# A change to a kernel

A Trainium2 kernel in raw Bass. Each change is traced through the code before it is run; then its result is given, and at the end why.

## The inputs

From the reference program:

~~~python
D_MODEL = 1024
BATCH = 1
SEQ = 256
DEPTH = 2
N_MIXERS = 4
HEAD_DIM = 64
N_HEADS = D_MODEL // HEAD_DIM
ROPE_THETA = 10000.0
RMS_EPS = 1e-6
NEG_INF = -1e30
ATTN_QBLOCK = 128
MOBA_BLOCK = 256
MOBA_TOPK = 3
MOBA_QCHUNK = 32
MLA_HEADS = N_HEADS
MLA_Q_LORA = 3 * D_MODEL // 8
MLA_KV_LORA = D_MODEL // 4
MLA_NOPE = HEAD_DIM
MLA_ROPE = HEAD_DIM // 2
MLA_V = HEAD_DIM
DIL_GROUPS = ((128, 1), (512, 4), (2048, 16))
DIL_HEADS = N_HEADS
DIL_BLOCK = 128
SB_HEADS = N_HEADS
SB_QBLOCK = 128
D_FF = ((8 * D_MODEL // 3 + 255) // 256) * 256
CONV_WIDTH = 3
CHUNK = 64
N_MIXERS_2 = 2
POOL_WINDOWS = (2, 4, 8, 16)
POOL_GROUPS = len(POOL_WINDOWS)
POOL_GW = D_MODEL // POOL_GROUPS
N_HEADS_2 = 16
HEAD_DIM_2 = D_MODEL // N_HEADS_2
LEFT_CHUNKS = 8
BAND_CHUNKS = LEFT_CHUNKS + 1
BAND = BAND_CHUNKS * CHUNK
REL_CLIP = 256
D_FF_2 = 2816
CONV_W = 3
N_A = (DEPTH + 1) // 2
N_B = DEPTH // 2
EPS = 1e-6
_drawn_inputs = setup_inputs
def setup_inputs(seed=0):
    out = dict(first_inputs(seed))
    for name, value in second_inputs(seed + 1).items():
        if name != "x":
            out[name + "_2"] = value
    return out
def setup_inputs(seed=0):
    import zlib
    import numpy as np
    out = dict(_drawn_inputs(seed))
    spreads = {}
    factors = {'norm_mix': 4.531,
     'b_q_norm': 8.0,
     'b_kv_norm': 8.0,
     'ffn_conv_b': 3.134,
     'mix_norm_2': 3.622,
     'ffn_norm_2': 3.356,
     'pool_b_2': 2.757,
     'attn_q_norm_2': 8.0,
     'attn_k_norm_2': 8.0,
     'attn_rel_bias_2': 5.712,
     'ffn_conv_b_2': 4.837}
    for name, (base, spread) in spreads.items():
        noise = np.random.default_rng([zlib.crc32(name.encode()), seed]).standard_normal(out[name].shape)
        drawn = base * np.exp(spread * noise) if base else spread * noise
        out[name] = jnp.asarray(drawn.astype(out[name].dtype))
    for name, factor in factors.items():
        out[name] = (out[name] * factor).astype(out[name].dtype)
    return out
~~~

## The kernel

This version passes the check below. Parts that the changes do not touch are left out, as marked.

~~~python
from contextlib import ExitStack
import numpy as np
import concourse.bass as bass
from concourse import mybir
F32 = mybir.dt.float32
F32R = mybir.dt.float32r
I32 = mybir.dt.int32
ALU = mybir.AluOpType
ACT = mybir.ActivationFunctionType
AX_X = mybir.AxisListType.X
S, D, KD = 256, 1024, 8
NF = 22
# ... lines 13 to 30 left out
A, F0, B, F1, POOL, F2, DD, F3 = range(8)
# ... lines 32 to 78 left out
def build(nc, dram, out):
    plan, first = unit_plan()
    N_UNITS = len(plan)
    with ExitStack() as ctx:
        def sb(name, shape, dt=F32, stack=ctx):
            return stack.enter_context(nc.sbuf_tensor(name, shape, dt))
        def off_line(name):
            sb(f"pad_{name}", [128, 8])
        def sem(name):
            return ctx.enter_context(nc.semaphore(name))
# ... lines 89 to 105 left out
        s_nat, s_ev, s_cp, s_vv = sem("s_nat"), sem("s_ev"), sem("s_cp"), sem("s_vv")
        s_turn, s_te, s_tk = sem("s_turn"), sem("s_te"), sem("s_tk")
        s_sc, s_msk, s_exp, s_nrm = sem("s_sc"), sem("s_msk"), sem("s_exp"), sem("s_nrm")
        s_tp, s_pt, s_av, s_oh, s_ol = sem("s_tp"), sem("s_pt"), sem("s_av"), sem("s_oh"), sem("s_ol")
# ... lines 110 to 113 left out
        s_kr, s_krr, s_krt, s_qr, s_rope, s_qrt, s_qre = (
# ... lines 115 to 144 left out
        wins = sb("wins", [128, NG, 384], F32, ffn_mem)
        ffn_mem.close()
        att_mem = ExitStack()
# ... lines 148 to 154 stand in the diff
        qT = [sb(f"qT{i}", [128, 2, S], F32, two) for i in range(2)]
        kT = [sb(f"kT{i}", [128, 2, S], F32, two) for i in range(2)]
        bm = [sb(f"bm{i}", [128, 4, 384], F32, two) for i in range(2)]
# ... lines 158 to 168 left out
        att_mem.close()
# ... lines 170 to 173 left out
        two_banks = [ctx.enter_context(nc.psum_tensor(f"banks{i}", [128, 2, 512], F32)) for i in range(2)]
        bank = [two_banks[i // 2][:, i % 2, :] for i in range(4)]
        SB = ctx.enter_context(nc.psum_tensor("SB", [128, 2, 512], F32))
        TB = ctx.enter_context(nc.psum_tensor("TB", [128, 2, 512], F32))
# ... lines 178 to 182 left out
        ident = cst("ident")
# ... lines 184 to 191 left out
        FLIP = [0, 0, 0, 0, 0, 0, 1, 1]
        def bk(s, i):
            return bank[(2 * FLIP[s] + i) % 4]
        def ffn_banks(s, i):
            b0, b1 = two_banks[FLIP[s]], two_banks[1 - FLIP[s]]
            return (TB, b0, b1, SB)[i % 4] if s == F2 else (b0, b1, TB, SB)[i % 4]
        def out_banks(c):
            return (SB, TB)[c - 2]
# ... lines 200 to 208 left out
        def gain_of(s, k):
            if s == POOL:
                return gg[:, k:k + 1]
            if s == A:
                return gx[:, k:k + 1]
            name, i = {F0: ("norm_ffn", 0), B: ("norm_mix_1", 0), F1: ("norm_ffn", 8),
                       F2: ("ffn_norm_2", 0), DD: ("mix_norm_2", 8), F3: ("ffn_norm_2", 8)}[s]
            return vcol(name, i + k)
# ... lines 217 to 223 stand in the diff
        def n_x(s, k):
            return 8 * s + k + 1
        def n_res(s, c):
# ... lines 227 to 230 left out
        MIX = {A: 0, B: 1, DD: 2}
        ROW = {F0: 1, F1: 2, POOL: 3, F2: 4, F3: 5}
        FOLD = {B: 1, DD: 4}
        COL = {A: 1, B: 2, POOL: 3, DD: 4}
        def n_ff(s, i):
            return 11 * LAYER[s] + i + 1
        def n_pair(s, j):
            return 8 * MIX[s] + j + 1
        def n_kh(g, h):
            return 2 * g + h + 1
        def n_te(s, g, part):
            return 8 * (0 if s == A else 1) + 2 * g + (2 - part)
        def n_h0(s, i):
            return 6 * (0 if s == A else 1) + i + 1
        def n_turn(s, i):
            return {A: 0, DD: 8}[s] + i + 1
        def n_vv(s, p, h):
            return {A: 0, DD: 4}[s] + 2 * p + h + 1
        def slot_bank(s, i, h):
            return bk(s, 2 * (i % 2) + h)
        def turn_bank(s, g, q):
            return TB[:, q, :] if g == 0 else slot_bank(s, KQ_SLOT[g], q)
# ... lines 253 to 259 stand in the diff
                e.wait_ge(s_lo, n - RAW + 1)
                e.dma_start(raw[n % RAW][:, 0:nk * w], dram[name][i]).then_inc(s_raw[n % RAW], 16)
            def load_bias(g):
                src, dst = dram["bias"][g], bm[g % 2]
                if g == 0:
                    e.wait_ge(s_used, first[DD])
                elif g >= 2:
                    e.wait_ge(s_msk, n_pair(DD, 2 * (g - 2) + 1))
# ... lines 268 to 270 left out
            BIAS_AT = [first[DD] + 6, first[DD] + 7, first[DD] + 13, first[DD] + 16]
            def load_quarter(n, q):
                at = slice(512 * q, 512 * q + 512)
                e.dma_start(raw[n][:, at], dram["a_first"][n, q]).then_inc(s_first[n][q], 16)
# ... lines 275 to 285 left out
            for n in range(RAW, N_UNITS):
# ... lines 287 to 290 left out
                if n == first[F1] + 6:
                    e.wait_ge(s_used, first[F1])
                    e.wait_ge(s_res, n_res(B, 3))
# ... lines 294 to 305 left out
        def tensor_program(e):
# ... lines 307 to 371 left out
            def norm_sums(s):
# ... lines 373 to 379 left out
                else:
                    e.wait_ge(s_add, n_add(s, 3))
                    token_sums(ssum, SB[:, 0, :]).then_inc(s_sum, 1)
# ... lines 383 to 449 left out
                        last.then_inc(s_used, 1)
                        n += 1
                        k0 += nk
# ... lines 453 to 478 stand in the diff
                        e.wait_ge(s_ve, 2)
                        e.wait_ge(s_qne, 2)
                    else:
                        e.wait_ge(s_ol, n_pair(s, j - 1))
                    if j == 4:
                        e.wait_ge(s_ve, 4)
# ... lines 485 to 495 stand in the diff
                        col = slice((2 * j + a) * 64, (2 * j + a) * 64 + 64)
                        last = e.matmul(b[o, q * 128:(q + 1) * 128], vv[:, h, col], pt[:, a, c * 128:(c + 1) * 128],
                                        start=(h == 0), stop=(c != 1), skip_group_check=True)
                last.then_inc(s_av, 1)
            def project_01(s, u, ks):
                for k in ks:
                    if k == 0:
                        weights_here(u + 1)
                        e.wait_ge(s_te, n_te(s, 3, 0))
                    e.wait_ge(s_ol, n_pair(s, k))
                    for c in range(2):
                        last = across(u + c, bk(s, c), k, ox, k, k == 0, k == KD - 1)
                        if k == KD - 1:
                            last.then_inc(s_used, 1)
# ... lines 510 to 516 stand in the diff
                    last.then_inc(s_used, 1)
            def heads_mixer(s):
                u = first[s]
                def warm_up():
                    e.wait_ge(s_ones, 1)
                    for i in range(9):
                        e.matmul(SB[:, 1, 0:128], ones[:, :], ones[:, :], start=True, stop=True,
                                 skip_group_check=True)
                def high(i, h, k):
                    wh, _ = unit(u + 2 * i + k // 4)
                    sl = slice(h * 128, (h + 1) * 128)
# ... lines 528 to 530 left out
                def low(i, h, k):
                    _, wl = unit(u + 2 * i + k // 4)
                    sl = slice(h * 128, (h + 1) * 128)
                    return e.matmul(slot_bank(s, i, h)[:, :], xx[:, k, 0, sl], wl[:, k % 4, :], start=False,
                                    stop=k == KD - 1, skip_group_check=True)
                def both_halves(i):
                    for k in range(KD):
                        n = u + 2 * i + k // 4
                        by_quarters = s == A and n < RAW
                        if i == 1 and k == (2 if s == A else 0):
# ... lines 541 to 545 left out
                        elif k % 4 == 0:
# ... lines 547 to 551 left out
                        elif k % 4 == 0:
# ... lines 553 to 559 left out
                def quarter(i, h, part):
                    n = u + 2 * i + part
                    if h == 0:
                        high_here(n)
                    if part == 0:
                        if i == 2:
                            e.wait_ge(s_nat if s == A else s_cp, n_kh(0, h))
                        elif i == 3:
# ... lines 568 to 575 stand in the diff
                        weights_here(n)
                    for k in range(4 * part, 4 * part + 4):
                        last = low(i, h, k)
                    if h == 1:
                        last.then_inc(s_used, 1)
                    elif part == 1:
                        last.then_inc(s_h0, 1)
                def turn_over(g):
                    if s == A:
                        e.wait_ge(s_nat, n_kh(g, 1))
# ... lines 586 to 589 left out
                    for q in range(2):
                        b = turn_bank(s, g, q)
                        if s == DD and q == 1 and g >= 2:
                            e.wait_ge(s_ol, n_pair(s, 2 * g - 3))
                        for c in range(2):
                            at = q * 256 + c * 128
                            for h in range(2):
                                last = e.transpose(b[:, c * 256 + h * 128:c * 256 + (h + 1) * 128],
                                                   nkq[:, h, at:at + 128], ident)
                        last.then_inc(s_turn, 1)
                def pair_scores(j):
                    g, c = j // 2, j % 2
                    if c == 0:
                        e.wait_ge(s_te, n_te(s, g, 0))
                    scores(s, j, [(qT[g % 2][64 * a:64 * a + 64, c, :], kT[g % 2][64 * a:64 * a + 64, c, :])
                                  for a in range(2)])
                def rows(*ks):
                    project_01(s, u + 12, ks)
                if s == A:
# ... lines 609 to 611 left out
                quarter(2, 0, 0)
                if s == A:
                    quarter(2, 0, 1)
# ... lines 615 to 720 stand in the diff
                u = first[B]
                def latent_half(i, h):
                    n = u + i
                    w = plan[n][3]
                    b = bk(s, 2 * (i // 2) + h)
                    wh, wl = unit(n)
                    sl = slice(h * 128, (h + 1) * 128)
# ... lines 728 to 739 left out
                    elif i % 2:
                        last.then_inc(s_lin, 1)
                LT = [TB[:, 0, 0:256], TB[:, 1, 0:256], SB[:, 1, 0:256]]
                def turn_latent(t, c):
# ... lines 744 to 749 left out
                    for h in range(2):
                        last = e.transpose(LT[t % 3][:, h * 128:(h + 1) * 128], cc[:, h, c * 128:(c + 1) * 128], ident)
# ... lines 752 to 809 left out
                def turn_query_rope():
                    e.wait_ge(s_rope, 2)
                    for b in range(4):
                        for h in range(2):
                            at = (b % 2) * 256 + h * 128
# ... lines 815 to 817 left out
                def group_scores(g):
# ... lines 819 to 822 left out
                    e.wait_ge(s_qre, g // 2 + 1)
                    blocks = ((0, 128, 128), (128, 256, 256))
                    for j in (2 * g, 2 * g + 1):
                        if g:
                            e.wait_ge(s_msk, n_pair(s, j - 2))
# ... lines 828 to 838 left out
                def rows(c, *ks):
                    for k in ks:
                        if k == 0:
                            weights_here(u + 10 + c)
                            e.wait_ge(*((s_qne, 4) if c == 0 else (s_msk, n_pair(s, 7))))
                        e.wait_ge(s_ol, n_pair(s, k))
                        last = across(u + 10 + c, out_bank(s, c), k, ox, k, k == 0, k == KD - 1)
                        if k == KD - 1:
                            last.then_inc(s_used, 1)
# ... lines 848 to 961 left out
        def scalar_program(e):
# ... lines 963 to 966 left out
            def hi(n):
                if n >= N_UNITS:
                    return
                _, _, nk, w = plan[n]
                e.wait_ge(s_raw[n % RAW], 16 * (n // RAW))
                if n >= RING:
                    e.wait_ge(s_used, n - RING + 1)
                e.activation(whi[n % RING][:, 0:nk * w], raw[n % RAW][:, 0:nk * w], ACT.Copy).then_inc(s_hi, 1)
            def split_x(s, k):
                e.activation(xx[:, k, 0, :], xT[:, k, :], ACT.Copy, scale=gain_of(s, k)).then_inc(s_xh, 1)
# ... lines 977 to 1027 left out
            def high_sums(s):
                e.wait_ge(s_fs, LAYER[s] + 1)
                e.activation(sx[:, 0, :], ssum[:, 0, :], ACT.Copy).then_inc(s_sh, 1)
            def ffn(s, func):
# ... lines 1032 to 1035 left out
                def finish(i):
                    e.wait_ge(s_hb, n_ff(s, i))
                    e.activation(hx[:, 2 * i:2 * i + 2, 0, :], hb[:, :, :], ACT.Copy).then_inc(s_hh, 1)
                for i in range(11):
                    g, ct = gp[i % 2], cts[i % 2]
                    e.wait_ge(s_used, u + 2 * i + 1)
                    e.activation(g[:, :, 2:S + 2], ffn_banks(s, 2 * i)[:, :, 256:512], ACT.Copy).then_inc(s_gl, 1)
# ... lines 1043 to 1050 left out
                    e.activation(ubs[i % 2][:, :, :], ffn_banks(s, 2 * i + 1)[:, :, 256:512], ACT.Copy).then_inc(s_ul, 1)
# ... lines 1052 to 1055 left out
                def halves(c):
                    m = 1 if c == 3 else 2
                    e.activation(rtmp[:, 0:m, :], ffn_banks(s, 2 + c)[:, 0:m, 256:512], ACT.Copy).then_inc(s_rl, 1)
# ... lines 1059 to 1074 left out
            def exp_table():
                e.activation(small[:, 0, 8:9], ident[:, 0:1], ACT.Exp)
            def exponentials(s, j):
                sc, low, lsum = scs[j % 4], stat(1, j), stat(2, j)
                e.wait_ge(s_msk, n_pair(s, j))
                for a in range(2):
                    for h, sl in HALVES:
                        last = e.activation(sc[:, a, sl], sc[:, a, sl], ACT.Exp, scale=-1.0,
                                            bias=low[:, 2 * h + a:2 * h + a + 1],
                                            accum_out=lsum[:, 2 * h + a:2 * h + a + 1])
# ... lines 1085 to 1096 stand in the diff
                    split_x(s + 1, 2 * c)
                    split_x(s + 1, 2 * c + 1)
                hi(u + 5)
# ... lines 1100 to 1111 left out
            def heads_mixer(s):
# ... lines 1113 to 1118 left out
                def natural(g, h):
                    half_here(KQ_SLOT[g], h)
                    e.wait_ge(s_rc, COL[s])
                    if g:
                        e.wait_ge(s_turn, n_turn(s, 2 * g - 1))
                    e.activation(nkq[:, h, :], slot_bank(s, KQ_SLOT[g], h)[:, :], ACT.Copy,
                                 scale=rcol[:, h:h + 1]).then_inc(s_cp, 1)
                    e.wait_ge(s_cp, n_kh(g, h))
                    if g:
                        e.wait_ge(s_hsq, g)
                    e.activation(hsq[:, h, :], nkq[:, h, :], ACT.Square).then_inc(s_ac, 1)
                def value(p, h):
                    half_here(V_SLOT[p], h)
                    e.wait_ge(s_rc, COL[s])
                    e.activation(vv[:, h, p * 512:(p + 1) * 512], slot_bank(s, V_SLOT[p], h)[:, :], ACT.Copy,
                                 scale=rcol[:, h:h + 1]).then_inc(s_vv, 1)
                def turned_over(g):
                    for part, t in ((1, kT), (0, qT)):
                        dst = t[g % 2]
                        e.wait_ge(s_turn, n_turn(s, 2 * g + 1 - part))
                        if g >= 2:
                            e.wait_ge(s_sc, n_pair(s, 2 * (g - 2) + 1))
                        kw = {"scale": (small[:, 10, 0:1] if part == 0 else vcol("k_norm", 0))} if s == DD else {}
                        e.activation(dst[:, :, :].rearrange("p c s -> p (c s)"),
                                     turn_bank(s, g, 1 - part)[:, :], ACT.Copy, **kw).then_inc(s_te, 1)
                if s == A:
                    hi(u + 5)
                    value(0, 0)
                    value(0, 1)
                    hi(u + 6)
                    turned_over(0)
# ... lines 1150 to 1191 stand in the diff
                    natural(0, 0)
                    natural(0, 1)
                    hi(u + 5)
                    hi(u + 6)
                    value(0, 0)
                    value(0, 1)
                    hi(u + 7)
                    turned_over(0)
# ... lines 1200 to 1246 stand in the diff
                u = first[B]
                junk = scs[0]
                def squares_kv(h):
# ... lines 1250 to 1254 left out
                    e.activation(junk[:, h, 0:256], bk(s, h)[:, 0:256], ACT.Square, scale=rcol[:, h:h + 1],
                                 accum_out=tcol[:, 2 + h:3 + h]).then_inc(s_lsq, 1)
                def squares_q(h):
# ... lines 1258 to 1261 left out
                    e.activation(scs[1][:, h, 0:384], bk(s, 2 + h)[:, 0:384], ACT.Square, scale=rcol[:, h:h + 1],
                                 accum_out=tcol[:, h:h + 1]).then_inc(s_lsq, 1)
                def latents_kv():
                    for h in range(2):
                        e.activation(krn[:, h, :], bk(s, h)[:, 256:288], ACT.Copy,
                                     scale=rcol[:, h:h + 1]).then_inc(s_kr, 1)
                    e.wait_ge(s_ly, 1)
                    for h in range(2):
                        e.activation(cc[:, h, 384:640], bk(s, h)[:, 0:256], ACT.Copy,
                                     scale=ly[:, 2 + h:3 + h]).then_inc(s_cc, 1)
                def latents_q():
                    e.wait_ge(s_ly, 2)
                    for h in range(2):
                        e.activation(cc[:, h, 0:384], bk(s, 2 + h)[:, 0:384], ACT.Copy,
                                     scale=ly[:, h:h + 1]).then_inc(s_cc, 1)
                LT = [TB[:, 0, 0:256], TB[:, 1, 0:256], SB[:, 1, 0:256]]
                def latent_hi(t, c):
                    gain = vcol("b_q_norm", c) if c < 3 else vcol("b_kv_norm", c - 3)
                    e.wait_ge(s_lt, t + 1)
                    e.activation(ox[:, 3 + c, 0, :], LT[t % 3], ACT.Copy, scale=gain).then_inc(s_ch, 1)
                def key_rope():
                    e.wait_ge(s_lt, 3)
                    e.activation(krt[:, :], LT[2], ACT.Copy).then_inc(s_krt, 1)
                def keys(b):
# ... lines 1286 to 1289 left out
                    e.activation(kn[:, 2 * b:2 * b + 2, :].rearrange("p c s -> p (c s)"), bk(s, b % 2)[:, :],
                                 ACT.Copy).then_inc(s_kne, 1)
                def value_block(h, c):
# ... lines 1293 to 1296 left out
                    e.activation(vv[:, h, c * 512:(c + 1) * 512], bk(s, 2 + (h if c == 0 else 0))[:, :],
                                 ACT.Copy).then_inc(s_ve, 1)
                def queries(b):
# ... lines 1300 to 1303 left out
                    e.activation(qn[:, 2 * b:2 * b + 2, :].rearrange("p c s -> p (c s)"),
                                 bk(s, (2, 3, 2, 2)[b])[:, :], ACT.Copy).then_inc(s_qne, 1)
                def query_rope(q):
                    e.wait_ge(s_qrt, q + 1)
                    e.activation(qr[:, 2 * q:2 * q + 2, :].rearrange("p c s -> p (c s)"), TB[:, q, :],
                                 ACT.Copy).then_inc(s_qre, 1)
# ... lines 1310 to 1414 left out
            def hi_quarter(n, q):
                at = slice(512 * q, 512 * q + 512)
# ... lines 1417 to 1442 left out
        def vector_program(e):
# ... lines 1444 to 1449 left out
            def lo(n):
                if n >= N_UNITS:
                    return
                _, _, nk, w = plan[n]
                e.wait_ge(s_hi, n + 1)
                e.tensor_tensor(wlo[n % RING][:, 0:nk * w], raw[n % RAW][:, 0:nk * w],
                                whi[n % RING][:, 0:nk * w].bitcast(F32), ALU.subtract).then_inc(s_lo, 1)
            def split_x(s, k):
                e.wait_ge(s_xh, n_x(s, k))
                e.scalar_tensor_tensor(out=xx[:, k, 1, :], in0=xT[:, k, :], scalar=gain_of(s, k),
                                       in1=xx[:, k, 0, :].bitcast(F32), op0=ALU.mult,
                                       op1=ALU.subtract).then_inc(s_xl, 1)
# ... lines 1462 to 1497 left out
            def low_sums(s):
                e.wait_ge(s_sh, LAYER[s] + 1)
                e.tensor_tensor(sx[:, 1, :], ssum[:, 0, :], sx[:, 0, :].bitcast(F32), ALU.subtract).then_inc(s_hs, 1)
            def norm_spread(s):
                e.wait_ge(s_sum, s + 1)
                v = rtmp[:, 0, :]
                e.tensor_scalar(v, SB[:, 0, 0:256], 1.0 / D, EPS, ALU.mult, ALU.add).then_inc(s_sr, 1)
# ... lines 1505 to 1512 left out
            def norm_row(s, q):
                e.wait_ge(s_row, 1)
                e.tensor_copy(rb[:, :], TB[:, q, 0:256]).then_inc(s_rb, 1)
# ... lines 1516 to 1561 left out
            def ffn(s):
# ... lines 1563 to 1577 left out
                def low(i):
                    e.wait_ge(s_hh, n_ff(s, i))
                    e.tensor_tensor(hx[:, 2 * i:2 * i + 2, 1, :], hb[:, :, :],
                                    hx[:, 2 * i:2 * i + 2, 0, :].bitcast(F32), ALU.subtract).then_inc(s_hl, 1)
# ... lines 1582 to 1643 left out
            def shifted(s, j, scale, mask):
                sc, low = scs[j % 4], stat(1, j)
                e.wait_ge(s_sc, n_pair(s, j))
                if j >= 4:
                    e.wait_ge(s_tp, n_pair(s, j - 4))
                for a in range(2):
                    for h, sl in HALVES:
                        last = e.tensor_tensor_reduce(sc[:, a, sl], score_banks(s, j)[:, a, sl], mask[:, a, sl], -scale, 3e38, ALU.add,
                                                      ALU.min, low[:, 2 * h + a:2 * h + a + 1])
                last.then_inc(s_msk, 1)
            def normalize(s, j):
                sc, lsum, linv = scs[j % 4], stat(2, j), stat(3, j)
                e.wait_ge(s_exp, n_pair(s, j))
                kept(e.reciprocal(linv, lsum))
                after_own()
                for a in range(2):
                    for h, sl in HALVES:
                        last = e.tensor_scalar(sc[:, a, sl], sc[:, a, sl], linv[:, 2 * h + a:2 * h + a + 1], None,
                                               ALU.mult)
                last.then_inc(s_nrm, 1)
            def output_lo(s, j):
# ... lines 1665 to 1670 stand in the diff
                lo(u + 5)
                split_x(s + 1, 0)
                split_x(s + 1, 1)
# ... lines 1674 to 1688 left out
            def heads_mixer(s):
                u = first[s]
                def begin():
                    if s == A:
                        lo(u + 3)
                    norm_col(s)
                    if s == A:
# ... lines 1696 to 1703 left out
                def rotated(g, h):
# ... lines 1705 to 1716 left out
                    if g or h:
                        e.wait_ge(s_nat, n_kh(g, h) - 1)
# ... lines 1719 to 1721 left out
                    e.wait_ge(s_ev, n_kh(g, h))
                    e.tensor_tensor(nkq[:, h, :], nkq[:, h, :], tm, ALU.add).then_inc(s_nat, 1)
                def normed(g):
                    ss, vs, ys, tt = (small[:, q, :] for q in (7, 8, 9, 11))
                    e.wait_ge(s_ac, 2 * g + 2)
                    e.tensor_reduce(ss, hsq[:, :, :].rearrange("p t (h d) -> p (t h) d", d=64), AX_X,
                                    ALU.add).then_inc(s_hsq, 1)
                    e.wait_ge(s_hsq, g + 1)
                    kept(e.tensor_scalar(vs, ss, 1.0 / 64, EPS, ALU.mult, ALU.add))
                    kept(rsqrt(vs, ys, tt))
                    after_own()
                    n16 = nkq[:, :, :].rearrange("p t (h d) -> p (t h) d", d=64)
                    e.tensor_tensor(n16, n16, ys.unsqueeze(2).to_broadcast([128, 16, 64]), ALU.mult).then_inc(s_ng, 1)
                def pair(j):
                    g, c = j // 2, j % 2
                    if s == A:
                        shifted(s, j, 0.125, mask0)
                    else:
                        if c == 0:
                            e.wait_ge(s_bm, 1)
                            e.wait_ge(s_bias, 48 * (g + 1))
                        shifted(s, j, 1.0, bm[g % 2][:, 2 * c:2 * c + 2, :])
                begin()
                if s == A:
                    rotated(0, 0)
                    lo(u + 4)
                    lo(u + 5)
# ... lines 1749 to 1793 stand in the diff
                    normed(0)
# ... lines 1795 to 1836 stand in the diff
                u = first[B]
                def latent_norm(part):
                    at = slice(2 * part, 2 * part + 2)
                    e.wait_ge(s_lsq, 4 - 2 * part)
                    kept(e.tensor_scalar(lv[:, at], tcol[:, at], 1.0 / (256 if part else 384), EPS, ALU.mult, ALU.add))
                    kept(rsqrt(lv[:, at], lt[:, at], rt))
                    after_own()
                    e.tensor_tensor(ly[:, at], lt[:, at], rcol, ALU.mult).then_inc(s_ly, 1)
                LT = [TB[:, 0, 0:256], TB[:, 1, 0:256], SB[:, 1, 0:256]]
                def latent_lo(t, c):
                    gain = vcol("b_q_norm", c) if c < 3 else vcol("b_kv_norm", c - 3)
                    e.wait_ge(s_ch, t + 1 if t < 2 else t)
                    e.scalar_tensor_tensor(out=ox[:, 3 + c, 1, :], in0=LT[t % 3], scalar=gain,
                                           in1=ox[:, 3 + c, 0, :].bitcast(F32), op0=ALU.mult,
                                           op1=ALU.subtract).then_inc(s_cl, 1)
# ... lines 1852 to 1863 left out
                def query_rope(h):
                    ps = bk(s, h)[:, :].rearrange("p (h d) -> p h d", d=32)
# ... lines 1866 to 1878 left out
                def pair(j):
                    shifted(s, j, 96 ** -0.5, mask0)
# ... lines 1881 to 1935 left out
            def pool_mixer():
# ... lines 1937 to 1950 left out
                def normed(*chunks):
                    for k in chunks:
                        kept(e.scalar_tensor_tensor(out=xT[:, k, :], in0=xT[:, k, :], scalar=vcol("norm_final", k),
                                                    in1=rb[:, :], op0=ALU.mult, op1=ALU.mult))
# ... lines 1955 to 1984 left out
            def lo_quarter(n, q):
                at = slice(512 * q, 512 * q + 512)
# ... lines 1987 to 1990 left out
                e.tensor_tensor(wlo[n][:, at], raw[n][:, at], whi[n][:, at].bitcast(F32),
                                ALU.subtract).then_inc(s_lo if q == 3 else s_lq, 1)
# ... lines 1993 to 2008 left out
        def gpsimd_program(e):
            e.wait_ge(s_used, first[DD])
# ... lines 2011 to 2047 left out
def constants():
# ... lines 2049 to 2057 left out
    k0, k1 = np.arange(128)[None, :], np.arange(256)[None, :]
# ... lines 2059 to 2064 left out
    both = []
# ... lines 2066 to 2068 left out
    return np.ascontiguousarray(np.stack(both, 1), dtype=np.float32)
# ... lines 2070 to 2110 left out
        for c, (k0, k1) in enumerate(((0, 1024), (1024, 2048), (2048, 2816))):
# ... lines 2112 to 2123 left out
~~~

## The check

Each version is built for the chip and then run in the instruction-level simulator with its race detector on. The run must end, and the outputs must be finite and agree with the reference within bounds. A version can fail by a data race, a semaphore race, a deadlock, NaN or inf, wrong values, a read of memory that it has not written, or a refusal by the build. The simulator fills memory that was never written with NaN and refuses most reads of bytes that still belong to an earlier tile. The race detector takes semaphore waits and drains, with what follows from them, as order. Queue order serves between TensorE's matmuls and transposes, except in the row-tile case below; on another engine it does not order a compute instruction's write after an earlier compute instruction's read, whatever the distance. It also counts as data races, when nothing orders them, two engines on one PSUM bank and 32-partition quadrant, reads included; two matmuls from different row tiles of one tiling mode into one bank and quadrant; and two Pool instructions in which different Q7 cores both read or both write the same 16 partitions, the cores being counted from each operand's start partition. A wait on an engine's compute instruction covers its earlier compute instructions. Most reads of SBUF or PSUM bytes last written under another tensor's name are refused, padding included.

## Change 1, to the kernel above

~~~diff
--- before.py
+++ after.py
@@ -148,7 +148,7 @@
         ox = sb("ox", [128, KD, 2, S], F32R, att_mem)
         vv = sb("vv", [128, 2, D], F32, att_mem)
         scs = [sb(f"sc{i}", [128, 2, 384], F32, att_mem) for i in range(4)]
-        pt = sb("pt", [128, 2, 384], F32, att_mem)
+        pts = [sb(f"pt{i}", [128, 2, 384], F32, att_mem) for i in range(2)]
         two = ExitStack()
         nkq = sb("nkq", [128, 2, 512], F32, two)
         hsq = sb("hsq", [128, 2, 512], F32, two)
@@ -217,7 +217,13 @@
         def stat(i, j):
             return small[:, 3 + i, 4 * (j % 4):4 * (j % 4) + 4]
         def score_banks(s, j):
-            return two_banks[FLIP[s]] if s == B and j % 2 else SB
+            if j % 2 == 0:
+                return SB
+            return two_banks[FLIP[s]] if s == B else TB
+        def turned_banks(s, j):
+            return TB if s == B else score_banks(s, j)
+        def turned_weights(s, j):
+            return pts[0] if s == B else pts[j % 2]
         def out_bank(s, c):
             return bk(s, (2, 0)[c]) if s == B else bk(s, c)
         HALVES = ((0, slice(0, 128)), (1, slice(128, 384)))
@@ -253,7 +259,7 @@
         def av_bank(s, j):
             if s == B:
                 return bk(s, 3)
-            return bk(s, {A: (1, 1, 3, 3), DD: (1, 3, 3, 1)}[s][j] if j < 4 else 3)
+            return bk(s, {A: (1, 3, 3, 2), DD: (3, 1, 3, 2)}[s][j // 2])
         def sync_program(e):
             def load(n):
                 name, i, nk, w = plan[n]
@@ -453,26 +459,26 @@
             def scores(s, j, heads):
                 if j == 0:
                     e.wait_ge(s_rc, COL[s])
-                else:
-                    e.wait_ge(s_msk, n_pair(s, j - 1))
+                elif j >= 2:
+                    e.wait_ge(s_pt, n_pair(s, j - 2))
+                b = score_banks(s, j)
                 for q0, k1 in ((0, 128), (128, 256)):
                     for a, (q, k) in enumerate(heads):
-                        last = e.matmul(SB[:, a, q0:q0 + k1], q[:, q0:q0 + 128], k[:, 0:k1], start=True, stop=True,
+                        last = e.matmul(b[:, a, q0:q0 + k1], q[:, q0:q0 + 128], k[:, 0:k1], start=True, stop=True,
                                         skip_group_check=True)
                 last.then_inc(s_sc, 1)
             def transposes(s, j):
                 e.wait_ge(s_nrm, n_pair(s, j))
-                if j >= 1:
-                    e.wait_ge(s_pt, n_pair(s, j - 1))
-                elif s == B:
-                    e.wait_ge(s_qre, 2)
+                if s == B:
+                    e.wait_ge(*((s_pt, n_pair(s, j - 1)) if j else (s_qre, 2)))
                 sc = scs[j % 4]
+                b = turned_banks(s, j)
                 for a in range(2):
                     for c in range(3):
-                        last = e.transpose(TB[:, a, c * 128:(c + 1) * 128], sc[:, a, c * 128:(c + 1) * 128], ident)
+                        last = e.transpose(b[:, a, c * 128:(c + 1) * 128], sc[:, a, c * 128:(c + 1) * 128], ident)
                 last.then_inc(s_tp, 1)
             def values(s, j):
-                b = av_bank(s, j)
+                b = av_bank(s, j) if s == B else av_bank(s, j)[:, 256 * (j % 2):256 * (j % 2) + 256]
                 e.wait_ge(s_pt, n_pair(s, j))
                 if s == B:
                     if j == 0:
@@ -485,11 +491,11 @@
                 else:
                     e.wait_ge(s_vv, n_vv(s, j // 4, 1))
                     if j in (0, 2):
-                        e.wait_ge(s_te, n_te(s, 1 + j // 2, 0))
-                    if s == DD and j in (1, 3):
-                        e.wait_ge(s_cp, n_kh((j + 3) // 2, 1))
-                    if j >= 1:
-                        e.wait_ge(s_ol, n_pair(s, j - 1))
+                        if s == A:
+                            e.wait_ge(s_te, n_te(s, 1 + j // 2, 0))
+                        else:
+                            e.wait_ge(s_cp, n_kh(2 + j // 2, 1))
+                pt = turned_weights(s, j)
                 for h, q, c in ((0, 0, 0), (0, 1, 1), (1, 1, 2)):
                     for a in range(2):
                         o = slice(64 * a, 64 * a + 64)
@@ -510,7 +516,10 @@
             def project(s, u, c, ks):
                 if ks[0] == 0:
                     weights_here(u + c)
-                    e.wait_ge(*((s_msk, n_pair(s, 7)) if c == 2 else (s_pt, n_pair(s, 7))))
+                    if s == B and c == 2:
+                        e.wait_ge(s_msk, n_pair(s, 7))
+                    else:
+                        e.wait_ge(s_pt, n_pair(s, 4 + c))
                 for k in ks:
                     last = across_wide(u + c, out_banks(c), k, ox, k, k == 0, k == KD - 1)
                 if ks[-1] == KD - 1:
@@ -568,8 +577,8 @@
                             e.wait_ge(s_vv, n_vv(s, 0, h))
                         else:
                             e.wait_ge(s_te, n_te(s, i - 3, 1 - h))
-                        if i >= 4 and h == 1:
-                            e.wait_ge(s_ol, n_pair(s, 2 * i - 7 - (s == DD)))
+                        if s == A and i >= 4 and h == 1:
+                            e.wait_ge(s_ol, n_pair(s, 2 * i - 7))
                     for k in range(4 * part, 4 * part + 4):
                         high(i, h, k)
                     if h == 0:
@@ -615,106 +624,88 @@
                     turn_over(0)
                     quarter(2, 1, 0)
                     pair_scores(0)
+                    pair_scores(1)
                     quarter(2, 1, 1)
-                    pair_scores(1)
                     quarter(3, 0, 0)
                     quarter(3, 0, 1)
                     turn_over(1)
                     transposes(s, 0)
+                    transposes(s, 1)
                     quarter(3, 1, 0)
                     quarter(3, 1, 1)
                     values(s, 0)
+                    values(s, 1)
                     pair_scores(2)
-                    transposes(s, 1)
+                    pair_scores(3)
                     quarter(4, 0, 0)
                     quarter(4, 0, 1)
-                    values(s, 1)
-                    pair_scores(3)
                     turn_over(2)
+                    quarter(4, 1, 0)
                     transposes(s, 2)
-                    quarter(4, 1, 0)
+                    transposes(s, 3)
                     quarter(4, 1, 1)
                     values(s, 2)
+                    values(s, 3)
                     pair_scores(4)
-                    transposes(s, 3)
+                    pair_scores(5)
                     quarter(5, 0, 0)
                     quarter(5, 0, 1)
-                    values(s, 3)
-                    pair_scores(5)
                     turn_over(3)
+                    quarter(5, 1, 0)
                     transposes(s, 4)
-                    quarter(5, 1, 0)
+                    transposes(s, 5)
                     quarter(5, 1, 1)
-                    pair_scores(6)
-                    transposes(s, 5)
-                    rows(0)
-                    values(s, 4)
-                    pair_scores(7)
-                    rows(1, 2)
-                    values(s, 5)
-                    transposes(s, 6)
-                    rows(3)
-                    values(s, 6)
-                    transposes(s, 7)
-                    rows(4)
-                    values(s, 7)
-                    rows(5, 6, 7)
-                    project(s, u + 12, 2, range(8))
                 else:
                     turn_over(0)
                     quarter(2, 0, 1)
                     pair_scores(0)
+                    pair_scores(1)
                     quarter(2, 1, 0)
                     quarter(2, 1, 1)
                     quarter(3, 0, 0)
-                    pair_scores(1)
                     quarter(3, 0, 1)
                     quarter(3, 1, 0)
                     turn_over(1)
                     transposes(s, 0)
+                    transposes(s, 1)
                     quarter(3, 1, 1)
                     quarter(4, 0, 0)
                     values(s, 0)
+                    values(s, 1)
                     pair_scores(2)
-                    transposes(s, 1)
+                    pair_scores(3)
                     quarter(4, 0, 1)
-                    values(s, 1)
                     quarter(4, 1, 0)
                     turn_over(2)
-                    pair_scores(3)
+                    quarter(4, 1, 1)
                     transposes(s, 2)
-                    quarter(4, 1, 1)
+                    transposes(s, 3)
                     quarter(5, 0, 0)
                     values(s, 2)
+                    values(s, 3)
                     pair_scores(4)
-                    transposes(s, 3)
+                    pair_scores(5)
                     quarter(5, 0, 1)
-                    values(s, 3)
                     quarter(5, 1, 0)
                     turn_over(3)
-                    pair_scores(5)
+                    quarter(5, 1, 1)
                     transposes(s, 4)
-                    quarter(5, 1, 1)
-                    rows(0)
-                    values(s, 4)
-                    pair_scores(6)
                     transposes(s, 5)
-                    rows(1, 2)
-                    values(s, 5)
-                    pair_scores(7)
-                    rows(3)
-                    transposes(s, 6)
-                    rows(4)
-                    project(s, u + 12, 2, range(2))
-                    values(s, 6)
-                    transposes(s, 7)
-                    rows(5)
-                    project(s, u + 12, 2, range(2, 4))
-                    values(s, 7)
-                    rows(6)
-                    project(s, u + 12, 2, range(4, 6))
-                    rows(7)
-                    project(s, u + 12, 2, range(6, 8))
+                rows(0)
+                values(s, 4)
+                values(s, 5)
+                pair_scores(6)
+                pair_scores(7)
+                rows(1, 2, 3, 4)
+                transposes(s, 6)
+                rows(5)
+                transposes(s, 7)
+                project(s, u + 12, 2, range(3))
+                values(s, 6)
+                values(s, 7)
+                project(s, u + 12, 2, range(3, 6))
+                rows(6, 7)
+                project(s, u + 12, 2, range(6, 8))
                 project(s, u + 12, 3, range(8))
             def latent_mixer():
                 s = B
@@ -1085,12 +1076,18 @@
                 last.then_inc(s_exp, 1)
             def weights_turned(s, j):
                 e.wait_ge(s_tp, n_pair(s, j))
-                if j >= 1:
-                    e.wait_ge(s_av, n_pair(s, j - 1))
-                e.activation(pt[:, :, :], TB[:, :, 0:384], ACT.Copy).then_inc(s_pt, 1)
+                back = 1 if s == B else 2
+                if j >= back:
+                    e.wait_ge(s_av, n_pair(s, j - back))
+                e.activation(turned_weights(s, j)[:, :, :], turned_banks(s, j)[:, :, 0:384],
+                             ACT.Copy).then_inc(s_pt, 1)
             def output_hi(s, j):
                 e.wait_ge(s_av, n_pair(s, j))
                 e.activation(ox[:, j, 0, :], av_bank(s, j)[:, 0:256], ACT.Copy).then_inc(s_oh, 1)
+            def outputs_hi(s, j):
+                e.wait_ge(s_av, n_pair(s, j + 1))
+                e.activation(ox[:, j:j + 2, 0, :], av_bank(s, j).rearrange("p (c s) -> p c s", c=2),
+                             ACT.Copy).then_inc(s_oh, 2)
             def mixer_end(s, u):
                 def split_pair(c):
                     e.wait_ge(s_res, n_res(s, c))
@@ -1150,42 +1147,38 @@
                     hi(u + 7)
                     hi(u + 8)
                     exponentials(s, 0)
+                    exponentials(s, 1)
                     hi(u + 9)
-                    exponentials(s, 1)
                     hi(u + 10)
                     turned_over(1)
                     weights_turned(s, 0)
+                    weights_turned(s, 1)
                     hi(u + 11)
-                    output_hi(s, 0)
-                    weights_turned(s, 1)
+                    outputs_hi(s, 0)
+                    hi(u + 12)
                     exponentials(s, 2)
-                    hi(u + 12)
-                    output_hi(s, 1)
+                    exponentials(s, 3)
                     turned_over(2)
                     weights_turned(s, 2)
-                    exponentials(s, 3)
+                    weights_turned(s, 3)
                     hi(u + 13)
-                    output_hi(s, 2)
-                    weights_turned(s, 3)
+                    outputs_hi(s, 2)
+                    hi(u + 14)
                     exponentials(s, 4)
-                    hi(u + 14)
-                    output_hi(s, 3)
+                    exponentials(s, 5)
                     turned_over(3)
+                    value(1, 0)
                     weights_turned(s, 4)
-                    value(1, 0)
-                    exponentials(s, 5)
+                    weights_turned(s, 5)
                     hi(u + 15)
                     value(1, 1)
+                    outputs_hi(s, 4)
                     exponentials(s, 6)
-                    output_hi(s, 4)
-                    weights_turned(s, 5)
                     exponentials(s, 7)
-                    output_hi(s, 5)
+                    hi(u + 16)
                     weights_turned(s, 6)
-                    output_hi(s, 6)
                     weights_turned(s, 7)
-                    output_hi(s, 7)
-                    hi(u + 16)
+                    outputs_hi(s, 6)
                     e.wait_ge(s_vec, 16)
                 else:
                     e.activation(small[:, 10, 0:1], vcol("q_norm", 0), ACT.Copy, scale=0.125)
@@ -1200,47 +1193,43 @@
                     natural(1, 0)
                     exponentials(s, 0)
                     hi(u + 8)
+                    exponentials(s, 1)
                     natural(1, 1)
                     hi(u + 9)
-                    exponentials(s, 1)
                     hi(u + 10)
+                    natural(2, 0)
                     turned_over(1)
                     weights_turned(s, 0)
-                    natural(2, 0)
+                    weights_turned(s, 1)
                     natural(2, 1)
                     hi(u + 11)
-                    output_hi(s, 0)
-                    weights_turned(s, 1)
+                    outputs_hi(s, 0)
+                    hi(u + 12)
                     exponentials(s, 2)
-                    output_hi(s, 1)
-                    hi(u + 12)
+                    exponentials(s, 3)
+                    natural(3, 0)
                     turned_over(2)
+                    hi(u + 13)
                     weights_turned(s, 2)
-                    natural(3, 0)
-                    exponentials(s, 3)
+                    weights_turned(s, 3)
                     natural(3, 1)
-                    hi(u + 13)
-                    output_hi(s, 2)
-                    weights_turned(s, 3)
+                    hi(u + 14)
+                    outputs_hi(s, 2)
                     exponentials(s, 4)
-                    output_hi(s, 3)
-                    hi(u + 14)
                     value(1, 0)
+                    exponentials(s, 5)
                     turned_over(3)
+                    hi(u + 15)
                     weights_turned(s, 4)
-                    exponentials(s, 5)
                     value(1, 1)
-                    output_hi(s, 4)
                     weights_turned(s, 5)
-                    hi(u + 15)
+                    outputs_hi(s, 4)
                     exponentials(s, 6)
-                    output_hi(s, 5)
                     exponentials(s, 7)
+                    hi(u + 16)
                     weights_turned(s, 6)
-                    output_hi(s, 6)
                     weights_turned(s, 7)
-                    output_hi(s, 7)
-                    hi(u + 16)
+                    outputs_hi(s, 6)
                 mixer_end(s, u + 12)
             def latent_mixer():
                 s = B
@@ -1665,6 +1654,10 @@
                 e.wait_ge(s_oh, n_pair(s, j))
                 e.tensor_tensor(ox[:, j, 1, :], av_bank(s, j)[:, 0:256], ox[:, j, 0, :].bitcast(F32),
                                 ALU.subtract).then_inc(s_ol, 1)
+            def outputs_lo(s, j):
+                e.wait_ge(s_oh, n_pair(s, j + 1))
+                e.tensor_tensor(ox[:, j:j + 2, 1, :], av_bank(s, j).rearrange("p (c s) -> p c s", c=2),
+                                ox[:, j:j + 2, 0, :].bitcast(F32), ALU.subtract).then_inc(s_ol, 2)
             def mixer_end(s, u):
                 residual(s, 0, u)
                 residual(s, 1, u + 1)
@@ -1749,45 +1742,41 @@
                     rotated(0, 1)
                     lo(u + 6)
                     rotated(1, 0)
+                    lo(u + 7)
                     pair(0)
-                    lo(u + 7)
+                    pair(1)
                     normalize(s, 0)
-                    pair(1)
                     rotated(1, 1)
                     normalize(s, 1)
                     lo(u + 8)
                     lo(u + 9)
                     rotated(2, 0)
                     lo(u + 10)
-                    output_lo(s, 0)
+                    lo(u + 11)
+                    outputs_lo(s, 0)
                     pair(2)
-                    lo(u + 11)
+                    pair(3)
                     rotated(2, 1)
                     normalize(s, 2)
-                    output_lo(s, 1)
+                    normalize(s, 3)
+                    lo(u + 12)
                     rotated(3, 0)
-                    pair(3)
-                    lo(u + 12)
-                    normalize(s, 3)
-                    output_lo(s, 2)
+                    lo(u + 13)
+                    outputs_lo(s, 2)
                     pair(4)
-                    lo(u + 13)
+                    pair(5)
                     rotated(3, 1)
                     normalize(s, 4)
-                    output_lo(s, 3)
-                    pair(5)
+                    normalize(s, 5)
                     lo(u + 14)
-                    normalize(s, 5)
+                    lo(u + 15)
+                    outputs_lo(s, 4)
                     pair(6)
-                    lo(u + 15)
                     pair(7)
                     normalize(s, 6)
-                    output_lo(s, 4)
                     normalize(s, 7)
-                    output_lo(s, 5)
-                    output_lo(s, 6)
-                    output_lo(s, 7)
                     lo(u + 16)
+                    outputs_lo(s, 6)
                     e.wait_ge(s_vec, 16)
                 else:
                     lo(u + 4)
@@ -1795,42 +1784,38 @@
                     lo(u + 5)
                     lo(u + 6)
                     pair(0)
+                    pair(1)
                     lo(u + 7)
                     normalize(s, 0)
+                    normalize(s, 1)
+                    normed(1)
                     lo(u + 8)
-                    normed(1)
-                    pair(1)
                     lo(u + 9)
-                    normalize(s, 1)
                     lo(u + 10)
                     normed(2)
-                    output_lo(s, 0)
+                    outputs_lo(s, 0)
                     pair(2)
+                    pair(3)
                     lo(u + 11)
-                    output_lo(s, 1)
                     normalize(s, 2)
-                    pair(3)
+                    normalize(s, 3)
                     lo(u + 12)
-                    normalize(s, 3)
+                    lo(u + 13)
                     normed(3)
-                    output_lo(s, 2)
+                    outputs_lo(s, 2)
                     pair(4)
-                    lo(u + 13)
-                    output_lo(s, 3)
-                    normalize(s, 4)
                     pair(5)
                     lo(u + 14)
+                    normalize(s, 4)
                     normalize(s, 5)
-                    output_lo(s, 4)
+                    lo(u + 15)
+                    outputs_lo(s, 4)
                     pair(6)
-                    lo(u + 15)
+                    pair(7)
                     normalize(s, 6)
-                    output_lo(s, 5)
-                    pair(7)
                     normalize(s, 7)
-                    output_lo(s, 6)
-                    output_lo(s, 7)
                     lo(u + 16)
+                    outputs_lo(s, 6)
                 mixer_end(s, u + 12)
             def latent_mixer():
                 s = B
~~~

### Trace

1. Hunks in order.
 - `pt` becomes `pts`, two [128,2,384] F32 buffers, +3072 bytes per partition.
 - `score_banks` gives SB for even j and, for A and DD, TB for odd j. New `turned_banks` and `turned_weights`.
 - `av_bank`: A (1,3,3,2), DD (3,1,3,2), indexed by j//2.
 - `scores`, `transposes`, `values` and `project` change their waits on s_msk, s_pt, s_ol, s_te and s_cp. `quarter` keeps its s_ol wait for A only.
 - The tensor order is paired, with one common tail.
 - Scalar: `weights_turned` uses `back` 2. `outputs_hi` copies two pairs and adds 2 to s_oh. Orders change.
 - Vector: `outputs_lo` adds 2 to s_ol. Orders change.

2. Bank map. `bk(A,i)` is bank[i]; `bk(DD,i)` is bank[(2+i)%4]. Even slots use bk0/bk1, odd slots bk2/bk3. The printed waits in `quarter` point to slot 0 = KQ 0, slot 1 = V 0, slots 2, 3, 4 = KQ 1, 2, 3 and slot 5 = V 1; the tables themselves are left out.

3. Score 1 has no wait in `scores`; can it land on TB while TB is still read? TB holds `turn_over(0)`, read by `turned_over(0)`. Score 0 just before has `e.wait_ge(s_te, n_te(s, g, 0))`, which for g=0 in A is 2, both reads. The PE issues score 1 after that wait, so TB is free.

4. In-place transposes. `transposes(s,1)` writes TB, where the mask step read score 1. It waits for s_nrm of pair 1, a vector increment later than that pair's mask instructions, so the read is covered. Then `weights_turned(1)` reads TB after s_tp. Score 3 returns to TB after `e.wait_ge(s_pt, n_pair(s, j - 2))`, pair 1. Trip j=7 waits for pair 5's s_pt. Both buffers turn over with an ordering wait.

5. `pts`. `weights_turned(2)` overwrites pts[0], read by `values(0)`, and waits for s_av of pair 0; j=7 waits for pair 5. B uses pts[0] and back 1. DD's first write of pts[1] follows A's `values(7)` through the scalar wait of `outputs_hi(6)`. `values` reads only what `weights_turned` of the same j wrote, under s_pt.

6. `values` for A.
 - j=0,1: bk1, columns 0:256 and 256:512. j=0 waits `n_te(s, 1, 0)`, the last read of `turn_over(1)` in bk1.
 - Does value 1's start=True damage pair 0? It clears bits of the whole bank and not data, as the Trainium skill's PSUM page says. Pair 0 is complete by then and accumulates no more. Within one pair, only columns 128:256 get a second matmul, after their own start, with no other start between. The sums hold.
 - Next writer of bk1: `quarter(4,1)`, behind s_ol of pair 2*4-7 = 1.
 - j=2,3: bk3 after te(2,0). `quarter(5,1)` waits s_ol of pair 3.
 - j=4,5: bk3 after `n_vv(s, 1, 1)`, when slot 5 has been copied out. j=6,7: bk2, whose last reader `value(1,0)` precedes that same increment.

7. `values` for DD, where `quarter` lost its s_ol wait.
 - j=0,1: bk3 after s_cp n_kh(2,1), the read of slot 3 half 1. The next writer is `turn_over(2)`, q=1, which waits s_ol of pair 2*2-3 = 1.
 - `quarter(4,1)` writes bk1, which no value has used yet; its te(1,0) wait suffices.
 - j=2,3: bk1 after n_kh(3,1). `turn_over(3)`, q=1, waits s_ol of pair 3.
 - `quarter(5,1)` on bk3 waits te(2,0), after `turn_over(2)`, already behind s_ol. j=4..7 are as in A. The lost wait is replaced by these.

8. Output pairs. `outputs_hi(j)` waits s_av of pair j+1, so both columns are finished before the scalar touches the bank; `outputs_lo` waits s_oh of j+1. Increments 2+2+2+2 give 8, the same total that n_pair expects. Row k=4 waits for 5 and passes at 6. The view "p (c s) -> p c s" is [128,2,256], matching ox[:, j:j+2, 0, :]; column block j%2 goes to ox[j] and ox[j+1]. The vector reads one PSUM tensor and one SBUF tensor, which is legal. The Trainium skill's quick reference says compute semaphores go by 1; does a 2 break? No printed line shows the builder refusing it, so it stays a residual risk.

9. Tail. `project` c=2 writes SB after s_pt of pair 6, the last SB read; c=3 writes TB after pair 7. project(range(3)) follows rows(1..5), whose s_ol waits cover ox 0..5; range(6,8) follows rows(6,7). s_used rises in order u+12, u+13, u+14, u+15. B keeps its old waits: s_msk 7 for c=2, s_pt 7 for c=3. F0 meets bk2/bk3 only after rows(7) waited for s_ol 8.

10. Could the orders deadlock in A? The old order put hi(u+12) before output_hi(1), while `quarter(4,1,0)` needed pair 1's output, so RING is at least 5. Take 5.
 - hi(u+11) needs unit u+6, used by `quarter(3,1,0)`, which does not need it. hi(u+12) needs u+7, before `values(0)`. hi(u+13) follows transposes 3, after `quarter(4,1,0)` used u+8. hi(u+14) follows values 3, u+9 done. hi(u+15) follows transposes 5, u+10 done. hi(u+16) needs u+11, `quarter(5,1,1)`, done.
 - Vector lo(u+11) waits for scalar `weights_turned(1)`, which needs normalize 1, earlier. lo(u+13) waits hi(u+13) behind transposes 3, needing normalize 3 and s_ol 2, both earlier.
 - rotated(3,1) needs `quarter(4,1,1)`, unlocked by outputs_lo(0). outputs_lo(4) precedes pair 6, and rows(4) waits only for it. No cycle.

11. DD. natural(2,0) needs `turn_over(1)`, before transposes 0; normed(1) is fed by natural(1,1), after scores 1. natural(2,1) needs `quarter(3,1,1)`, issued before `values(0)`, which waits for it. natural(3,0) needs `turn_over(2)`, fed by normed(2) and outputs_lo(0). lo(u+13) waits hi(u+13), after turned_over(2), whose needs are already met. natural(3,1) follows `quarter(4,1,1)`; normed(3) follows it. value(1,0) needs `quarter(5,0,1)`, after score 5, which wants s_pt of pair 3 only. turned_over(3) needs normed(3) and s_ol of pair 3, both ahead. bm loads wait for masks 1 and 3, before pairs 4 and 6.

12. Slots `scs[j % 4]` and `stat`: pair 4 waits s_tp of pair 0, issued earlier; pair 7 waits for 3. The SBUF total cannot be formed, since most allocations are left out; growth is 3 KiB.

13. Weighing: every moved access closes on a printed wait. The riskiest is `values` pairs sharing bk3 in DD, closed by `turn_over`'s `e.wait_ge(s_ol, n_pair(s, 2 * g - 3))`. Residual doubts are hidden lines, space and the increment of 2. The forecast is a pass.

Verdict before the run: it passes the check (chance of passing: 80 in 100).

### Result

The version passed the check.

## Why change 1 passed

A near version failed with a data race:

~~~text
PsumBankConflict: PSUM bank conflict (core 0): Activation READ(banks0) and the earlier PE WRITE(banks0) both use PSUM bank 1, partitions 0-31, and nothing orders them: the earlier instruction is PE instruction #252 and engine Activation is only synchronized with PE instructions through #247.
Prior Instruction I-5067 :  PE Matmult out=[dt.float32@banks0_set+896:[[1024, 64], [1, 128]]] in=[dt.float32@pt1_set+256:[[768, 128], [1, 128]], dt.float32@vv_set+1152:[[2048, 128], [1, 64]]] start_tensor_calc=False stop_tensor_calc=True tile_size=(128, 64) tile_position=(0, 0) 
[cut]
~~~

From that version to this one (the hunks that bear on the fault; 18 others are left out):

~~~diff
--- before.py
+++ after.py
@@ -1085,5 +1084,9 @@
             def output_hi(s, j):
                 e.wait_ge(s_av, n_pair(s, j))
-                e.activation(ox[:, j, 0, :], av_bank(s, j), ACT.Copy).then_inc(s_oh, 1)
+                e.activation(ox[:, j, 0, :], av_bank(s, j)[:, 0:256], ACT.Copy).then_inc(s_oh, 1)
+            def outputs_hi(s, j):
+                e.wait_ge(s_av, n_pair(s, j + 1))
+                e.activation(ox[:, j:j + 2, 0, :], av_bank(s, j).rearrange("p (c s) -> p c s", c=2),
+                             ACT.Copy).then_inc(s_oh, 2)
             def mixer_end(s, u):
                 def split_pair(c):
@@ -1152,6 +1155,5 @@
                     weights_turned(s, 1)
                     hi(u + 11)
-                    output_hi(s, 0)
-                    output_hi(s, 1)
+                    outputs_hi(s, 0)
                     hi(u + 12)
                     exponentials(s, 2)
~~~

The riskiest place is one PSUM bank holding two pairs: `values` puts pair 0 in columns 0:256 and pair 1 in 256:512, and the tensor program issues the two in succession. The base kernel's `values` waited for `s_ol` of pair j-1, so a pair's bank had been read out before the next `values`. The change drops that wait for A and DD and replaces it with `e.wait_ge(s_av, n_pair(s, j + 1))` in `outputs_hi`.

The near version still called `output_hi(s, 0)`, which waits only for `n_pair(s, j)`. Its message names PE instruction #252. The output `banks0_set+896` is bank 1, column 384; `pt1_set+256` is pts[1], c=2; `vv_set+1152` is h=1, column 128, so j=1, a=0. That is the fifth of the six matmuls of `values(s, 1)`. Activation was ordered only through #247, which fits the last matmul of `values(s, 0)`. The Activation instruction is cut; the reader is likely A's `output_hi(s, 0)`.

The deciding rule comes from the PSUM page and the check: collisions go by bank and 32-partition quadrant, so disjoint columns do not help. `outputs_hi` starts after both pairs. `outputs_lo` follows through `s_oh`. For pairs 0 to 3 the bank's next writers wait for `s_ol` in `quarter` (A) or `turn_over` (DD); for pairs 4 to 7 the `s_ol` waits of `project_01` come before the next layer's writes.

The trace in hindsight. The forecast was right. Step 8 decided it: `outputs_hi(j)` waits for `s_av` of pair j+1, "so both columns are finished before the scalar touches the bank". Steps 6, 7 and 9 close the banks' later writers. One clause of step 6 is false: "with no other start between". The a=1 matmul with start=True on columns 128:256 of the pair comes between a=0's start and a=0's second matmul. It does no harm, because it writes partitions 64 to 127 and so clears the bits of other quadrants only; the step's conclusion stands. The pass settles for the build and simulator the doubts about space (3072 added bytes per partition) and about an increment of 2 on a compute semaphore; the chip was not run. Step 2's slot map and step 10's ring of 5 rested on left-out lines, the latter inferred from the old order; step 11 also leans on unprinted waits.

To carry over. When two accumulation results are packed into one PSUM bank and issued back to back, check that the first reader on another engine waits for the last matmul into that bank and quadrant, not only for the matmuls into its own columns.
